# A change to a kernel

A Trainium2 kernel in raw Bass. Each change is traced through the code before it is run; then its result is given, and at the end why.

## The inputs

From the reference program:

~~~python
D_MODEL = 1024
BATCH = 1
SEQ = 256
DEPTH = 2
GRID_W = 64
CTX_LEN = 256
D_MIX = D_MODEL
EPS = 1e-6
LB_FLOOR = 1e-30
NEG_BIG = -1e4
A_HEADS = 4
A_HD = 64
A_WIDTH = A_HEADS * A_HD
CHUNK = 64
B_GROUPS = 4
B_WIDTH = D_MIX // 4
B_GW = B_WIDTH // B_GROUPS
POOL_WINDOWS = (2, 4, 8, 16)
C_HEADS = 8
C_KV_HEADS = 2
C_HD = 64
C_WIDTH = C_HEADS * C_HD
C_KV_WIDTH = C_KV_HEADS * C_HD
Q_BLOCK = 128
ROPE_THETA = 10000.0
N_EXPERTS = 16
N_GROUPS = 4
E_PER_GROUP = N_EXPERTS // N_GROUPS
TOP_K = 2
D_EXPERT = D_MODEL // 2
IN_SIZES = (A_WIDTH, A_WIDTH, A_WIDTH, A_WIDTH, A_WIDTH, B_WIDTH, C_WIDTH, C_KV_WIDTH, C_KV_WIDTH)
IN_COLS = 5 * A_WIDTH + B_WIDTH + C_WIDTH + 2 * C_KV_WIDTH
kernel_name = "hybrid_hgrn2_pool_gqa_grouped_moe_dit"
_drawn_inputs = setup_inputs
def setup_inputs(seed: int = 0) -> dict:
    key = jax.random.key(seed)
    ks = jax.random.split(key, 21)
    def nrm(k, shape, s):
        return jax.random.normal(k, shape, jnp.float32) * s
    return {
        "x": nrm(ks[0], (BATCH, SEQ, D_MODEL), 1.0),
        "c": nrm(ks[1], (BATCH, D_MODEL), 1.0),
        "ctx": nrm(ks[2], (BATCH, CTX_LEN, D_MODEL), 1.0),
        "c_ctx": nrm(ks[3], (D_MODEL,), 1.0),
        "w_mod": nrm(ks[4], (DEPTH, D_MODEL, 6 * D_MODEL), 0.5 * D_MODEL ** -0.5),
        "b_mod": nrm(ks[5], (DEPTH, 6 * D_MODEL), 0.02),
        "norm1_g": 1.0 + nrm(ks[6], (DEPTH, D_MODEL), 0.05),
        "norm2_g": 1.0 + nrm(ks[7], (DEPTH, D_MODEL), 0.05),
        "w_in": nrm(ks[8], (DEPTH, D_MODEL, IN_COLS), D_MODEL ** -0.5),
        "w_out": nrm(ks[9], (DEPTH, D_MIX, D_MODEL), D_MIX ** -0.5),
        "hgrn_lb": nrm(ks[10], (DEPTH, 2, A_WIDTH), 1.0),
        "hgrn_norm_g": 1.0 + nrm(ks[11], (DEPTH, A_HD), 0.05),
        "pool_w": nrm(ks[12], (DEPTH, B_GROUPS, B_GW, B_GW), B_GW ** -0.5),
        "pool_scale": 1.0 + nrm(ks[13], (DEPTH, B_WIDTH), 0.05),
        "q_norm_g": 1.0 + nrm(ks[14], (DEPTH, C_HD), 0.05),
        "k_norm_g": 1.0 + nrm(ks[15], (DEPTH, C_HD), 0.05),
        "router_w": nrm(ks[16], (D_MODEL, N_EXPERTS), D_MODEL ** -0.5),
        "router_b": nrm(ks[17], (N_EXPERTS,), 0.01),
        "moe_w_gate": nrm(ks[18], (DEPTH, N_EXPERTS, D_MODEL, D_EXPERT), D_MODEL ** -0.5),
        "moe_w_up": nrm(ks[19], (DEPTH, N_EXPERTS, D_MODEL, D_EXPERT), D_MODEL ** -0.5),
        "moe_w_down": nrm(ks[20], (DEPTH, N_EXPERTS, D_EXPERT, D_MODEL), D_EXPERT ** -0.5),
    }
def setup_inputs(seed=0):
    import zlib
    import numpy as np
    out = dict(_drawn_inputs(seed))
    spreads = {}
    factors = {'q_norm_g': 3.849,
     'k_norm_g': 8.0,
     'hgrn_lb': 3.827,
     'hgrn_norm_g': 3.914,
     'pool_scale': 3.199}
    for name, (base, spread) in spreads.items():
        noise = np.random.default_rng([zlib.crc32(name.encode()), seed]).standard_normal(out[name].shape)
        drawn = base * np.exp(spread * noise) if base else spread * noise
        out[name] = __import__('jax').numpy.asarray(drawn.astype(out[name].dtype))
    for name, factor in factors.items():
        out[name] = (out[name] * factor).astype(out[name].dtype)
    return out
~~~

## The kernel

This version passes the check below. Parts that the changes do not touch are left out, as marked.

~~~python
def build(nc, T, debug=None):
    import concourse.bass as bass
    from concourse import mybir
    from concourse.alu_op_type import AluOpType as ALU
    from contextlib import ExitStack
    f32, f32r, i32, u32, u8 = mybir.dt.float32, mybir.dt.float32r, mybir.dt.int32, mybir.dt.uint32, mybir.dt.uint8
    ACT, AX = mybir.ActivationFunctionType, mybir.AxisListType.X
    P = 128
    D = T["x"].shape[-1]
    SEQ, CTX = T["x"].shape[1], T["ctx"].shape[1]
    L = T["w_mod"].shape[0]
    KD = D // P
    HD = 64
    TT = SEQ + CTX
    NT = TT // P
    NE = T["router_w"].shape[1]
    NG = 4
    EG = NE // NG
    FE = T["moe_w_gate"].shape[-1]
    KF = FE // P
    CAP = TT
    EPS = 1e-6
    LEVELS = [1, 2, 4, 8, 16, 32, 64]
    SLAB = KD * 512
    NMOD, NIN, NWO = 6 * D // 512, 5, D // 512
    NSL = NMOD + NIN + NWO
    QK = 640
    NEG = -1e30
    ctx = ExitStack()
    with ctx:
        def sb(name, shape, dt=f32):
            return ctx.enter_context(nc.sbuf_tensor(name, shape, dt))
        def sem(name):
            return ctx.enter_context(nc.semaphore(name))
# ... lines 35 to 37 left out
        before = sb("before", [P, P])
# ... lines 39 to 52 left out
        offs = sb("offs", [P, NE + 4], i32)
        rconst = sb("rconst", [P, 2 * NE])[:]
        with ExitStack() as turn:
            tsb = lambda name, shape, dt=f32: turn.enter_context(nc.sbuf_tensor(name, shape, dt))
            ring = tsb("ring", [P, 2, SLAB])
            actT = tsb("actT", [P, KD, TT])
# ... lines 59 to 64 left out
        ps = [ctx.enter_context(nc.psum_tensor(f"bank{i}", [P, 512], f32)) for i in range(8)]
        X_s = nc.dram_tensor("expert_in", [2 * TT + CAP, D], f32).ap()
        Y_s = nc.dram_tensor("expert_out", [2 * TT + CAP, D], f32).ap()
        def cut(tensor, start):
            at = [start]
            def take(n):
                at[0] += n
                return tensor[:, at[0] - n:at[0]]
            return take
# ... lines 74 to 81 left out
        KG = [take(1024), take(1024)]
        QF = [take(1024), take(1024)]
        qk_same = take(1024)
        tots = [take(1024), take(1024)]
        KP = [take(1024).rearrange("p (c t) -> p c t", c=2) for _ in range(2)]
        QP = [take(2048).rearrange("p (c a t) -> p c a t", c=2, a=2) for _ in range(2)]
# ... lines 88 to 100 left out
        PT = take(1024).rearrange("p (b k) -> p b k", b=2)
# ... lines 102 to 105 left out
        ZW = 272
        take = cut(rows[:].rearrange("p a b -> p (a b)"), 0)
        Z = [take(4 * ZW).rearrange("p (c s t) -> p c s t", c=2, s=2) for _ in range(3)]
# ... lines 109 to 113 left out
        raw = [take(SLAB) for _ in range(3)]
# ... lines 115 to 117 left out
        y_e = take(D)
# ... lines 119 to 140 left out
        LONG_FROM = P
        UNITS = 6 * NE
        ORDER = [[2, 3, 0, 1], [3, 2, 1, 0]]
        def proj_groups(l):
            lat = range(tiles_of(l))
            return ([("cq", j) for j in lat] + [("ck", j) for j in range(NT)]
                    + [("q", 0), ("q", 1), ("f", (0, 0)), ("f", (0, 1)), ("f", (1, 0)), ("f", (1, 1))] + [("v", j) for j in range(NT)]
                    + [("b", 0), ("b", 1)] + [("g", j) for j in lat])
        def tiles_of(l):
            return NT if l == 0 else SEQ // P
        PROJ = [proj_groups(l) for l in range(L)]
        QK_NORM = [{8: 0, 11: 1, 14: 2, 16: 3}, {6: 0, 8: 1, 10: 2, 12: 3}]
        QK_TURN = [{12: 0, 15: 1, 18: 2, 21: 3}, {9: 0, 11: 1, 13: 2, 15: 3}]
        NCONST, NGAIN = 16 * 11, 8
        m_ = lambda l, a: [("m", l, s) for s in a]
        w_ = lambda k, l, a: [(k, l, s) for s in a]
        IN_ORDER = (3, 4, 0, 1, 2)
        RING = (m_(0, range(5)) + w_("i", 0, IN_ORDER) + m_(0, range(5, 11)) + w_("o", 0, range(NWO)) + m_(0, [11]) + m_(1, [0, 1, 2])
                + m_(1, range(3, 8)) + w_("i", 1, IN_ORDER) + m_(1, [8, 9]) + w_("o", 1, range(NWO)) + m_(1, [10, 11]))
        RING_LOOP = [RING.index(("m", 1, 3)), len(RING)]
        AMONG = [{5: 5, 11: 6, 17: 7, 24: 8}, {8: 8}]
        AFTER_ATTN = [9, 9]
        IN_STATES = [[10], []]
        ROUTER_MODS = [[(1, 0), (1, 1), (1, 2)], [(1, 10), (1, 11)]]
        def wanted_half(l, z, w, a):
            if l == 0:
                return z.rearrange("p (n a w) -> p n a w", a=2, w=w)[:, :, a, :]
            return z.rearrange("p (c t) -> p c t", c=2)[:, :, 0:SEQ].rearrange("p c (n a w) -> p c n a w", a=2, w=w)[:, :, :, a, :]
        def wanted_q(l, z, tot, w, a, b):
            if l == 0:
                nb = 1024 // (2 * w)
                return wanted_half(l, z, w, a), tot.rearrange("p (n a) -> p n a", a=2)[:, :, b:b + 1].broadcast_to([P, nb, w])
            nb = SEQ // (2 * w)
            t = tot.rearrange("p (c n) -> p c n", c=2)[:, :, 0:2 * nb].rearrange("p c (n a) -> p c n a", a=2)[:, :, :, b:b + 1]
            return wanted_half(l, z, w, a), t.broadcast_to([P, 2, nb, w])
        def lane(l, z, w, a):
            return z[:, :, 0:tiles_of(l) * P].rearrange("p c (n a w) -> p c n a w", a=2, w=w)[:, :, :, a, :]
        def used(key):
            return RING.index(key) + 1
        def mod_bank(l, s):
            return 6 + s % 2 if (l, s) in [(0, a) for a in range(5)] + [(1, a) for a in range(3, 8)] else 7
        def mod_free(l, s):
            m = NMOD * l + s
            return m - 1 if mod_bank(l, s) != mod_bank(*divmod(m - 1, NMOD)) else m
        PH = [2 * NT, 6 * NT]
        names = """consts x_in cond_in gains mod_ev condm wl0 wl1 slab_used mod_mm ht ht_ev sqs rstd_d rstd_p rows_d
        proj proj_a proj_d sgm kq_d qk_p qkt qkt_ev sc scmax sexp pnorm ptr pt_ev pv pv_ev
        zbuf bpool dp ymm ymix hq zeroed dg dg_ev lvcp lvup lvdn lvmm lvA kgt kgt_ev umm umask stv omm o_ev ogn rd_p otr omix wo wo_ev
        lg sig ohs posm slots_d scat xl0 xl1 xtr x_round x_rest gate silu up a_d atr a_round a_rest w_round w_rest down y_d y_a ystore moe_used
        gat comb out_s vstep astep pstep lbx lbd memz pres
        ginit repack xdone proj_x condx o_fin qk_d2 modb gnb comb_a comb_v comb_p xtr2""".split()
        S = {n: sem("s_" + n) for n in names}
        gats = [sem(f"s_gathered{i}") for i in range(NT)]
        LONG = [{n: sem(f"s_long{l}_{n}") for n in "x xT w xe gu silu a aT aTe y yh ye store".split()} for l in range(L)]
        ml = [sem(f"s_expert_slab{i}") for i in range(3)]
        class Eng:
            def __init__(self, eng):
                self.e, self.n = eng, {}
            def up(self, name, k=1):
                self.n[name] = self.n.get(name, 0) + k
                return self.n[name]
            def wait(self, name, value):
                self.e.wait_ge(S[name], value)
            def next(self, name, k=1):
                self.e.wait_ge(S[name], self.up(name, k))
            def lag(self, name, value):
                if value > 0:
                    self.e.wait_ge(S[name], value)
            def step(self, ins, name):
                ins.then_inc(S[name], 1)
                self.e.wait_ge(S[name], self.up(name))
        block = ctx.enter_context(nc.Block())
        def w_view(w, cols):
            return w[:, cols].rearrange("(p k) n -> p k n", k=KD)
        def long_lists(eng, l):
            n_max = eng.value_load(offs[0:1, NE + 2:NE + 3], min_val=0, max_val=TT)
            return eng.If(n_max > LONG_FROM)
        @block.sync
        def _(sp):
            E = Eng(sp)
            n = [0]
            def slabs(upto):
                while n[0] < upto:
                    kind, l, c = RING[n[0]]
                    width = 256 if (kind, c) == ("i", 4) else 512
                    cols = slice(512 * c, 512 * c + width)
                    if kind == "o":
                        src = T["w_out"][l][:, cols].rearrange("(k p) n -> p k n", p=P)
                    else:
                        src = w_view(T["w_mod" if kind == "m" else "w_in"][l], cols)
                    E.lag("slab_used", n[0] - 1)
                    if n[0] in (RING_LOOP[0], RING_LOOP[0] + 1):
                        E.wait("moe_used", UNITS + (1 if n[0] % 2 == 0 else 2))
                    sp.dma_start(ring[:, n[0] % 2, :].rearrange("p (k n) -> p k n", k=KD)[:, :, 0:width], src).then_inc(S[f"wl{n[0] % 2}"], 16)
                    n[0] += 1
            slabs(2)
            for a, src in enumerate((T["x"][0], T["ctx"][0])):
                sp.dma_start(x_sb[64 * a:64 * a + 64, :, :], src.rearrange("(i p) d -> p i d", p=64)).then_inc(S["x_in"], 16)
            for l in range(L):
                slabs(used(("o", l, NWO - 1)))
                wg, wu, wd = T["moe_w_gate"][l], T["moe_w_up"][l], T["moe_w_down"][l]
                def expert_slab(e, k):
                    w = (wg, wu, wd)[k]
                    kk = KF if k == 2 else KD
                    src = w[e] if isinstance(e, int) else w[bass.ds(e, 1)].rearrange("o a b -> (o a) b")
                    src = src.rearrange("(p k) n -> p (k n)", k=kk)
                    sp.dma_start(raw[k], src).then_inc(ml[k], 16)
                def expert_rows(e, u):
                    at = sp.value_load(offs[0:1, e:e + 1] if isinstance(e, int) else offs[0:1, bass.ds(e, 1)],
                                       min_val=0, max_val=2 * TT)
                    sp.dma_start(xe[:, u, :], X_s[bass.ds(at, P), :]).then_inc(S[f"xl{u}"], 16)
                if l == 0:
                    slabs(used(("m", l, 11)))
                E.wait("slab_used", used(("o", l, NWO - 1)))
                for k in range(3):
                    expert_slab(0, k)
                slabs(RING_LOOP[l])
                E.next("scat", 16 * 2 * (NT if l == 0 else SEQ // P))
                E.next("slots_d", 1)
                for u in range(2):
                    expert_rows(u, u)
                def next_expert(i, u):
                    for k in range(3):
                        sp.wait_ge(S["w_rest"], i * 12 + (UNITS * l + 6 * u + 2 * k + 2))
                        expert_slab(i * 2 + (u + 1), k)
                    sp.wait_ge(S["xtr2"], i * 2 + ((NE + 1) * l + u + 1))
                    expert_rows(i * 2 + (2 + u), u)
                with sp.Fori(0, NE // 2 - 1) as i:
                    for u in range(2):
                        next_expert(i, u)
                next_expert(NE // 2 - 1, 0)
                if l == 0:
                    slabs(RING_LOOP[0] + 2)
                E.wait("moe_used", (UNITS + 4) * (l + 1))
                E.wait("ystore", 16 * (NE * (l + 1) + 1))
                with long_lists(sp, l):
                    O, nj = LONG[l], tiles_of(l)
                    with sp.Fori(0, NE) as e:
                        for k in range(3):
                            w, kk = (wg, wu, wd)[k], KF if k == 2 else KD
                            src = w[bass.ds(e, 1)].rearrange("o a b -> (o a) b").rearrange("(p k) n -> p (k n)", k=kk)
                            sp.dma_start(raw[k], src).then_inc(O["w"], 16)
                        at = sp.value_load(offs[0:1, bass.ds(e, 1)], min_val=0, max_val=2 * nj * P)
                        for j in range(nj):
                            sp.dma_start(xe[:, 0, :], X_s[bass.ds(at + j * P, P), :]).then_inc(O["x"], 16)
                            sp.wait_ge(O["yh"], e * nj + (j + 1))
                            sp.wait_ge(O["ye"], e * nj + (j + 1))
                            sp.dma_start(Y_s[bass.ds(at + j * P, P), :], y_e).then_inc(O["store"], 16)
            for i in range(SEQ // P):
                E.wait("comb_p" if i % 2 else "comb", NT // 2 + 1)
                sp.dma_start(T["out"][0, i * P:(i + 1) * P, :], x_sb[:, 2 * i, :]).then_inc(S["out_s"], 16)
            E.wait("out_s", 16 * (SEQ // P))
        @block.gpsimd
        def _(pool):
            E = Eng(pool)
            g = nc.gpsimd
            def powr(dst, src, l_src, sem_out):
                E.step(g.tensor_tensor(dst, src, mhalf[:, 0:src.shape[-1]] if len(src.shape) == 2 else
                                       mhalf[:, 0:src.shape[1] * src.shape[2]].rearrange("p (a b) -> p a b", a=src.shape[1]),
                                       ALU.pow), sem_out)
            E.step(g.memset(mhalf, -0.5), "pstep")
            g.memset(pool_bd[:], 0.0).then_inc(S["memz"], 1)
            g.memset(ones[:], 1.0).then_inc(S["memz"], 1)
            g.memset(actT[:], 0.0).then_inc(S["memz"], 1)
            for l in range(L):
                nt2 = NT if l == 0 else SEQ // P
                E.next("rstd_d")
                powr(rstd[:, 0:NT], ss[:, 0:NT], None, "rstd_p")
                M = 8
                E.wait("ht", PH[l])
                for z in Z:
# ... lines 312 to 320 left out
                def finish(zsum, p0, c, half):
                    E.step(g.tensor_tensor(dv(p0, c), zsum[p0:p0 + 64, c, :, M - half:M - half + SEQ], ic(p0, c), ALU.mult), "pstep")
                    E.step(g.tensor_tensor(dv(p0, c), dv(p0, c), x0(p0, c), ALU.subtract), "dp")
# ... lines 324 to 367 left out
                    E.wait("ginit", 16)
                tiles = range(NT) if l == 0 else range(SEQ // P)
                for i in tiles:
                    for c in range(2):
                        g.indirect_dma_start(out=X_s, out_offset=bass.IndirectOffsetOnAxis(ap=idx[:, c, i:i + 1], axis=0),
                                             in_=rows[:, i, :], in_offset=None).then_inc(S["scat"], 16)
                E.wait("ystore", 16 * (NE * (l + 1) + 1))
                with long_lists(pool, l):
                    pool.wait_ge(LONG[l]["store"], 16 * NE * tiles_of(l))
                for i in tiles:
                    for c in range(2):
                        g.indirect_dma_start(out=yg[:, i, c, :], out_offset=None, in_=Y_s[0:2 * TT, :],
                                             in_offset=bass.IndirectOffsetOnAxis(ap=idx[:, c, i:i + 1], axis=0)
                                             ).then_inc(gats[i], 16)
                for i in tiles:
# ... lines 383 to 389 left out
        def _(pe):
            E = Eng(pe)
            mm, tr = nc.tensor.matmul, nc.tensor.transpose
            n = [0]
            def slab_in(key):
                assert RING[n[0]] == key
                s = n[0] % 2
                pe.wait_ge(S[f"wl{s}"], 16 * (n[0] // 2 + 1))
                n[0] += 1
                return ring[:, s, :].rearrange("p (k n) -> p k n", k=KD)
            def rows_transposed(i):
                for kk in range(2):
                    g_ = E.n.get("ht", 0)
                    E.lag("ht_ev", g_ - 1)
                    for k in range(4):
                        last = tr(ps[2 + g_ % 2][:, k * P:(k + 1) * P], rows[:, i, 4 * kk + k::KD], ident[:])
                    last.then_inc(S["ht"], 1)
                    E.up("ht")
            def mod_slab(l, s):
                if (l, s) in ((0, 0), (1, 4)):
                    E.next("condm")
                E.lag("mod_ev", mod_free(l, s))
                w = slab_in(("m", l, s))
                for k in range(KD):
                    last = mm(ps[mod_bank(l, s)][:], cmix[:, k, :], w[:, k, :], start=(k == 0), stop=(k == KD - 1))
                last.then_inc(S["slab_used"], 1)
            for l in range(L):
                nt2 = NT if l == 0 else SEQ // P
                for s in (range(5) if l == 0 else [7]):
                    mod_slab(l, s)
                if l == 0:
                    E.wait("consts", NCONST)
                    E.wait("memz", 3)
                for i in range(NT):
                    E.next("rows_d")
# ... lines 425 to 427 left out
                def proj(out, k, lhsT, rhs):
                    return mm(out, lhsT, rhs, start=(k == 0), stop=(k == KD - 1))
                def group():
                    b = 4 + E.n.get("proj", 0) % 4
                    E.lag("proj_d", E.n.get("proj", 0) - 3)
                    E.up("proj")
                    return ps[b]
                def qk_turned(j):
                    E.next("qk_d2")
                    g_ = E.n.get("qkt", 0)
                    E.lag("qkt_ev", g_ - 1)
                    for c in range(4 if j < nt2 else 0):
                        tr(ps[g_ % 2][:, c * P:(c + 1) * P], qkr[:, j % 2, c * P:(c + 1) * P], ident[:])
                    tr(ps[2 + g_ % 2][:, 0:P], qkr[:, j % 2, 4 * P:5 * P], ident[:]).then_inc(S["qkt"], 1)
                    E.up("qkt")
# ... lines 443 to 461 left out
                            pe.sem_inc(S["slab_used"], 1)
# ... lines 463 to 468 left out
                def scores(u):
                    j, h = units[u]
                    a = 64 * (h // 4)
                    g_ = E.n.get("sc", 0)
                    E.lag("sexp", g_ - 2)
                    keys = slice(0, TT) if j < SEQ // P else slice(SEQ, TT)
                    nk = keys.stop - keys.start
                    mm(ps[g_ % 3][:, 0:nk], qT[a:a + 64, h % 4, j * P:(j + 1) * P], kT[a:a + 64, keys],
                       start=True, stop=True).then_inc(S["sc"], 1)
                    E.up("sc")
                def values(u):
                    j, h = units[u]
                    kt = range(NT) if j < SEQ // P else range(SEQ // P, NT)
                    E.next("pnorm")
                    g_ = E.n.get("ptr", 0)
                    E.lag("pt_ev", g_ - 1)
                    for m, _ in enumerate(kt):
                        last = tr(ps[3 + g_ % 2][:, m * P:(m + 1) * P], Pb[:, g_ % 4, m * P:(m + 1) * P], ident[:])
                    last.then_inc(S["ptr"], 1)
                    E.up("ptr")
                    return g_, kt
                def outv(u, g_, kt):
                    j, h = units[u]
                    E.next("pt_ev")
                    E.lag("pv_ev", g_ - 1)
                    for m, t_ in enumerate(kt):
                        last = mm(ps[5 + g_ % 2][0:64, 0:P], qkv[:, t_, QK + 64 * (h // 4):QK + 64 * (h // 4) + 64],
                                  PT[:, g_ % 2, m * P:(m + 1) * P], start=(m == 0), stop=(m == len(kt) - 1))
                    last.then_inc(S["pv"], 1)
                    E.up("pv")
# ... lines 499 to 582 left out
                    pe.sem_inc(S["slab_used"], 1)
# ... lines 584 to 586 left out
                def logits(i):
                    E.wait("ht_ev", E.n["ht"] - 2 * (nt2 - 1 - i) if i == nt2 - 1 else E.n["ht"] - 2)
                    for k in range(KD):
                        last = mm(ps[4][:, i * NE:(i + 1) * NE], actT[:, k, i * P:(i + 1) * P], rw[:, k, :],
                                  start=(k == 0), stop=(k == KD - 1))
                    return last
# ... lines 593 to 612 left out
                def x_transposed(u, h):
                    for k in range(4 * h, 4 * h + 4):
                        last = tr(ps[X0 + h][:, (k % 4) * P:(k % 4 + 1) * P], xe[:, u, k::KD], ident[:])
                    last.then_inc(S["xtr2" if h else "xtr"], 1)
# ... lines 617 to 620 left out
                def half_slab(i, u, m, banks, act2, kk):
                    pe.wait_ge(S["w_rest"], i * 12 + (UNITS * l + 6 * u + m + 1))
                    w = split[:, (6 * u + m) % 4].rearrange("p a (k n) -> p a k n", k=kk // 2)
                    for h, bank in enumerate(banks):
                        for k in range(kk // 2):
                            ka = m % 2 * (kk // 2) + k
                            for a, b in ((0, 0), (0, 1), (1, 0)):
                                last = mm(ps[bank][:], act2[:, a, ka, :], w[:, b, k, 512 * h:512 * h + 512],
                                          start=(ka == 0 and a + b == 0), stop=(ka == kk - 1 and a == 1))
                    last.then_inc(S["moe_used"], 1)
                with pe.Fori(0, NE // 2) as i:
                    for u in range(2):
                        pe.wait_ge(S["x_rest"], i * 4 + (2 * b17 + 2 * u + 2))
                        for m in range(4):
                            half_slab(i, u, m, (GB,) if m < 2 else (UB,), xs, KD)
# ... lines 636 to 639 left out
                        x_transposed(1 - u, 0)
                        pe.wait_ge(S["a_d"], i * 2 + (b16 + u + 1))
                        for k in range(KF):
                            last = tr(ps[AB][:, k * P:(k + 1) * P], act_e[:, k::KF], ident[:])
                        last.then_inc(S["atr"], 1)
                        x_transposed(1 - u, 1)
                        pe.wait_ge(S["a_rest"], i * 2 + (b16 + u + 1))
                        pe.wait_ge(S["y_d"], i * 2 + (b17 + u + 1))
                        pe.wait_ge(S["y_a"], i * 2 + (b17 + u + 1))
                        for m in (4, 5):
                            half_slab(i, u, m, (D0, D1), acs, KF)
                E.wait("y_d", b17 + NE + 1)
                E.wait("y_a", b17 + NE + 1)
                E.wait("x_rest", 2 * (b17 + NE + 1))
                with long_lists(pe, l):
                    O, nj = LONG[l], tiles_of(l)
# ... lines 656 to 685 left out
        def _(act):
            E = Eng(act)
            A = nc.scalar.activation
            def copy(o, i):
                return A(o, i, ACT.Copy)
            def bias(l, a, b):
                act.dma_start(mod[:, a:b, :].rearrange("p a n -> p (a n)"),
                              T["b_mod"][l:l + 1, a * D:b * D].broadcast_to([P, (b - a) * D])).then_inc(S["modb"], 16)
            def norm_gain(l, name, halves=(0, 1)):
                for h in halves:
                    dst = gn_half_1 if (name, h) == ("norm1_g", 1) else gn_half[h]
                    act.dma_start(dst, T[name][l:l + 1, 512 * h:512 * h + 512].broadcast_to([P, 512])).then_inc(S["gnb"], 16)
            def gains(l):
                act.dma_start(gain_qk[:, 0, :], T["q_norm_g"][l:l + 1, :].broadcast_to([P, HD])).then_inc(S["gains"], 16)
                act.dma_start(gain_qk[:, 1, :], T["k_norm_g"][l:l + 1, :].broadcast_to([P, HD])).then_inc(S["gains"], 16)
                act.dma_start(gain_o[:], T["hgrn_norm_g"][l:l + 1, :].broadcast_to([P, HD])).then_inc(S["gains"], 16)
                for gi in range(4):
                    a = 64 * (gi % 2)
                    act.dma_start(pool_bd[a:a + 64, gi // 2, a:a + 64], T["pool_w"][l, gi]).then_inc(S["gains"], 16)
                act.dma_start(pool_sc[:], T["pool_scale_cols"][l]).then_inc(S["gains"], 16)
# ... lines 706 to 708 left out
            E.step(A(cond[:], cond[:], ACT.Silu), "condx")
            bias(0, 0, 2)
            act.dma_start(gn[:, 0, :], T["norm1_g"][0:1, :].broadcast_to([P, D])).then_inc(S["modb"], 16)
            act.dma_start(ident[:], T["k_ident"]).then_inc(S["consts"], 16)
# ... lines 713 to 720 left out
            for l_ in range(2):
                act.dma_start(lbr[:, l_, :], T["hgrn_lb_cols"][l_]).then_inc(S["consts"], 16)
            E.wait("memz", 3)
            gains(0)
            act.dma_start(X_s[2 * TT:2 * TT + CAP, :].rearrange("(a p) d -> p a d", p=P),
                          actT[:].rearrange("p k t -> p (k t)")[:, 0:4 * D].rearrange("p (a d) -> p a d", a=4)).then_inc(S["ginit"], 16)
            act.dma_start(Y_s[0:P, 0:64], actT[:, 0, 0:64]).then_inc(S["ystore"], 16)
            E.wait("slab_used", 2)
            bias(0, 2, 6)
            E.next("lbd")
            E.step(A(lbe[:, 0:8], lbe[:, 0:8], ACT.Exp), "lbx")
            E.wait("ginit", 16)
            E.wait("ystore", 16)
            for l in range(L):
                nt2 = NT if l == 0 else SEQ // P
                E.wait("x_in", 32)
                def squares(tiles, ts, jb):
                    for i in range(tiles):
                        if l:
                            E.wait("comb_p" if i % 2 else "comb", i // 2 + 1)
                        E.step(A(jb, x_sb[:, ts[i], :], ACT.Square, accum_out=ss[:, i:i + 1]), "sqs")
                squares(NT, range(NT), junk2 if l else junk[:, 0, :])
                def ht_evac(n, mixed):
                    for _ in range(n):
                        for kk in range(2):
# ... lines 746 to 748 left out
                            if mixed:
                                dst = actT[:].rearrange("p k (s t) -> p (k s) t", s=2)[:, 8 * kk:8 * kk + 8, 64 * i:64 * i + 64]
                                src = ps[2 + g_ % 2][:].rearrange("p (a t) -> p a t", t=64)
                            else:
                                dst = actT[:, 4 * kk:4 * kk + 4, i * P:(i + 1) * P]
                                src = ps[2 + g_ % 2][:].rearrange("p (a t) -> p a t", t=P)
                            E.step(copy(dst, src), "ht_ev")
                        htile[0] += 1
                htile = [0]
                if l:
                    bias(1, 5, 6)
                ht_evac(NT, True)
                norm_gain(l, "norm2_g")
                def qk_out(j):
                    g_ = E.n.get("qkt", 0)
                    E.next("qkt")
                    if j < nt2:
                        E.step(copy(qT[:, :, j * P:(j + 1) * P], ps[g_ % 2][:].rearrange("p (c t) -> p c t", c=4)), "astep")
                    E.step(copy(kT[:, j * P:(j + 1) * P], ps[2 + g_ % 2][:, 0:P]), "qkt_ev")
# ... lines 768 to 812 left out
                for v, w in enumerate(LEVELS):
                    if v >= 2:
                        E.wait("lvmm", len(LEVELS) * NT * l + nt2 * (v - 1))
                    for z, done in ((1, "lvup"), (0, "lvdn")):
                        qf, kg = (y.rearrange("p (c t) -> p c t", c=2) for y in (QF[z], KG[z]))
                        for a in range(2):
                            if v and a == 0:
                                E.wait(done, 3 * (len(LEVELS) * l + v - 1) + 1)
                            hs = slice(64 * a, 64 * a + 64)
                            copy(lane(l, QP[v % 2][hs, :, a, :], w, 1 - z), lane(l, qf[hs], w, 1 - z)).then_inc(S["lvcp"], 1)
                        if v:
# ... lines 824 to 831 left out
                for j in range(nt2):
                    E.next("otr")
                    dst = actT[:, 0:2, :]
                    if l == 0:
                        s_, i0 = j // 2, 2 * (j % 2)
                        dst = dst.rearrange("p c (i s t) -> p c i s t", i=4, s=2)[:, :, i0:i0 + 2, s_, :]
                        src = ps[4 + j][:, 0:256].rearrange("p (c i t) -> p c i t", c=2, i=2)
                    else:
                        dst = dst[:, :, j * P:(j + 1) * P]
                        src = ps[4 + j][:, 0:256].rearrange("p (c t) -> p c t", c=2)
                    E.step(copy(dst, src), "omix")
                for i in range(nt2):
                    E.next("xdone")
# ... lines 845 to 848 left out
                    norm_gain(1, "norm1_g", (0,))
                E.next("lg")
                E.step(A(rtmp[:, 0:nt2 * NE], ps[4][:, 0:nt2 * NE], ACT.Sigmoid), "sig")
                GB, UB, AB, X0, X1, D0, D1 = 0, 1, 2, 3, 4, 5, 6
                b17, b16 = (NE + 1) * l, NE * l
                def w_rounded(i, u, m):
                    act.wait_ge(ml[m // 2], i * 32 + 16 * (b16 + u + 1))
                    act.wait_ge(S["moe_used"], i * 12 + ((UNITS + 4) * l + 6 * u + m + 1))
                    copy(split[:, (6 * u + m) % 4, 0, :], raw[m // 2][:, m % 2 * (SLAB // 2):(m % 2 + 1) * (SLAB // 2)]
                         ).then_inc(S["w_round"], 1)
                E.wait("slab_used", RING_LOOP[l])
                for m in range(2):
                    w_rounded(0, 0, m)
                E.wait("scat", 16 * 2 * (NT if l == 0 else NT + SEQ // P))
                if l == 0:
                    bias(1, 2, 5)
                    E.wait("gnb", 48)
                    norm_gain(1, "norm1_g", (1,))
                    gains(1)
                def x_rounded(i, u, h):
                    act.wait_ge(S["xtr2" if h else "xtr"], i * 2 + (b17 + u + 1))
                    copy(xs[:, 0, 4 * h:4 * h + 4, :], ps[X0 + h][:].rearrange("p (k s) -> p k s", k=4)).then_inc(S["x_round"], 1)
                def expert_act(i, u, more):
                    for m in (2, 3):
                        w_rounded(i, u, m)
                    act.wait_ge(S["moe_used"], i * 12 + ((UNITS + 4) * l + 6 * u + 6))
                    A(sgl, ps[GB][:], ACT.Silu).then_inc(S["silu"], 1)
                    for m in (4, 5):
                        w_rounded(i, u, m)
                    x_rounded(i, u + 1, 0)
                    act.wait_ge(S["atr"], i * 2 + (b16 + u + 1))
                    copy(acs[:, 0], ps[AB][:].rearrange("p (k s) -> p k s", k=KF)).then_inc(S["a_round"], 1)
                    x_rounded(i, u + 1, 1)
                    if more:
                        for m in range(2):
                            w_rounded(i, u + 1, m)
                    act.wait_ge(S["moe_used"], i * 12 + ((UNITS + 4) * l + 6 * u + 10))
                    act.wait_ge(S["ystore"], i * 32 + 16 * (b16 + u + 1))
                    copy(y_e[:, 0:512], ps[D0][:]).then_inc(S["y_a"], 1)
                    act.wait_ge(S["y_a"], i * 2 + (b17 + u + 2))
                    act.wait_ge(S["y_d"], i * 2 + (b17 + u + 2))
                    at = act.value_load(offs[0:1, bass.ds(i * 2 + u, 1)], min_val=0, max_val=2 * TT)
                    act.dma_start(Y_s[bass.ds(at, P), :], y_e).then_inc(S["ystore"], 16)
                for h in range(2):
                    x_rounded(0, 0, h)
                act.sem_inc(S["y_a"], 1)
                with act.Fori(0, NE // 2 - 1) as i:
                    for u in range(2):
                        expert_act(i, u, True)
                for u in range(2):
                    expert_act(NE // 2 - 1, u, u == 0)
                with long_lists(act, l):
                    O, nj = LONG[l], tiles_of(l)
                    with act.Fori(0, NE) as e:
                        for j in range(nj):
                            act.wait_ge(O["gu"], e * nj + (j + 1))
# ... lines 905 to 909 left out
        def _(dve):
            E = Eng(dve)
            v = nc.vector
            def st(ins):
                E.step(ins, "vstep")
            def tt(o, a, b, op, name="vstep"):
                E.step(v.tensor_tensor(o, a, b, op), name)
            def conditioning(a, c, name="vstep"):
                E.step(v.tensor_copy(cmix[:, :, 64 * a:64 * a + 64], cond[:, c, :].unsqueeze(2).broadcast_to([P, KD, 64])), name)
            def mod_out(l, s):
# ... lines 920 to 925 left out
                if s == 8:
                    E.wait("gnb", 32 + 64 * l)
                E.wait("slab_used", used(("m", l, s)))
                dst = mod[:, seg, 512 * half:512 * half + 512]
                tt(dst, ps[mod_bank(l, s)][:], dst, ALU.add, "mod_ev")
# ... lines 931 to 954 left out
            for l in range(L):
# ... lines 956 to 959 left out
                def norm_rows(n, ts, seg):
                    E.next("sqs", n)
                    E.step(v.tensor_scalar(ss[:, 0:n], ss[:, 0:n], 1.0 / D, EPS, ALU.mult, ALU.add), "rstd_d")
                    E.next("rstd_p")
                    for i in range(n):
                        st(v.scalar_tensor_tensor(out=rows[:, i, :], in0=x_sb[:, ts[i], :], scalar=rstd[:, i:i + 1],
                                                  in1=mod[:, seg + 1, :], op0=ALU.mult, op1=ALU.mult))
                        tt(rows[:, i, :], rows[:, i, :], mod[:, seg, :], ALU.add, "rows_d")
# ... lines 968 to 970 left out
                def qk_stats():
                    tt(sqk, qkv[:, :, 0:QK], qkv[:, :, 0:QK], ALU.mult)
                    st(v.tensor_reduce(ssq, sqk.rearrange("p j (h d) -> p j h d", d=HD), AX, ALU.add))
                    E.step(v.tensor_scalar(ssq, ssq, 1.0 / HD, EPS, ALU.mult, ALU.add), "kq_d")
# ... lines 975 to 1034 left out
                def mixcols(k, a, j):
                    o = actT[a:a + 64, k, :]
                    if l == 0:
                        return o.rearrange("p (i s t) -> p i s t", i=4, s=2)[:, 2 * (j % 2):2 * (j % 2) + 2, j // 2, :]
                    return o[:, j * P:(j + 1) * P]
# ... lines 1040 to 1139 left out
                R = cut(rtmp, 0)
# ... lines 1141 to 1149 left out
                tt(r3(sel, NE), r3(scs, NE), rb[:].unsqueeze(1).broadcast_to([P, nt2, NE]), ALU.add)
                def first_max(dst, src, groups, n, top, tmp, red):
                    st(v.tensor_reduce(top, r3(src, n), AX, ALU.max))
                    tt(r3(tmp, n), r3(src, n), bc(top, groups, n), ALU.is_equal)
                    tt(r3(tmp, n), r3(tmp, n), rconst[:, 0:n].unsqueeze(1).broadcast_to([P, groups, n]) if n == NE else
                       rconst[:, NE - n:NE].unsqueeze(1).broadcast_to([P, groups, n]), ALU.mult)
                    st(v.tensor_reduce(red, r3(tmp, n), AX, ALU.max))
                    tt(r3(dst, n), r3(tmp, n), bc(red, groups, n), ALU.is_equal)
# ... lines 1158 to 1194 left out
                st(v.tensor_reduce(m16[:, 0:1], cnt, AX, ALU.max))
                st(v.tensor_copy(offs[:, NE + 2:NE + 3], m16[:, 0:1]))
                E.step(v.tensor_copy(offs[:, 0:NE + 2], ca[:, 0:NE + 2]), "slots_d")
                GB, UB, AB, X0, X1, D0, D1 = 0, 1, 2, 3, 4, 5, 6
                b17, b16 = (NE + 1) * l, NE * l
                for m in ROUTER_MODS[l][1:]:
                    mod_out(*m)
                def w_rest(i, u, m):
                    dve.wait_ge(S["w_round"], i * 12 + (UNITS * l + 6 * u + m + 1))
                    pl = (6 * u + m) % 4
                    v.tensor_tensor(split[:, pl, 1, :], raw[m // 2][:, m % 2 * (SLAB // 2):(m % 2 + 1) * (SLAB // 2)],
                                    split[:, pl, 0, :].bitcast(f32), ALU.subtract).then_inc(S["w_rest"], 1)
                def x_rest(i, u, h):
                    dve.wait_ge(S["x_round"], i * 4 + (2 * b17 + 2 * u + h + 1))
                    v.tensor_tensor(xs[:, 1, 4 * h:4 * h + 4, :], ps[X0 + h][:].rearrange("p (k s) -> p k s", k=4),
                                    xs[:, 0, 4 * h:4 * h + 4, :].bitcast(f32), ALU.subtract).then_inc(S["x_rest"], 1)
                def expert_dve(i, u, more):
                    for m in (2, 3, 4):
                        w_rest(i, u, m)
                    dve.wait_ge(S["moe_used"], i * 12 + ((UNITS + 4) * l + 6 * u + 8))
                    dve.wait_ge(S["silu"], i * 2 + (b16 + u + 1))
                    v.tensor_tensor(act_e, sgl, ps[UB][:], ALU.mult).then_inc(S["a_d"], 1)
                    x_rest(i, u + 1, 0)
                    dve.wait_ge(S["a_round"], i * 2 + (b16 + u + 1))
                    v.tensor_tensor(acs[:, 1], ps[AB][:].rearrange("p (k s) -> p k s", k=KF), acs[:, 0].bitcast(f32),
                                    ALU.subtract).then_inc(S["a_rest"], 1)
                    w_rest(i, u, 5)
                    x_rest(i, u + 1, 1)
                    if more:
                        for m in range(2):
                            w_rest(i, u + 1, m)
                    dve.wait_ge(S["moe_used"], i * 12 + ((UNITS + 4) * l + 6 * u + 10))
                    dve.wait_ge(S["ystore"], i * 32 + 16 * (b16 + u + 1))
                    v.tensor_copy(y_e[:, 512:1024], ps[D1][:]).then_inc(S["y_d"], 1)
                for m in range(2):
                    w_rest(0, 0, m)
                for h in range(2):
                    x_rest(0, 0, h)
                dve.sem_inc(S["y_d"], 1)
                with dve.Fori(0, NE // 2 - 1) as i:
                    for u in range(2):
                        expert_dve(i, u, True)
                for u in range(2):
                    expert_dve(NE // 2 - 1, u, u == 0)
                with long_lists(dve, l):
                    O, nj = LONG[l], tiles_of(l)
                    with dve.Fori(0, NE) as e:
                        for j in range(nj):
                            dve.wait_ge(O["xT"], e * nj + (j + 1))
# ... lines 1244 to 1249 left out
                            dve.wait_ge(O["y"], e * nj + (j + 1))
                            v.tensor_copy(y_e[:, 0:512], ps[D0][:]).then_inc(O["yh"], 1)
                            v.tensor_copy(y_e[:, 512:1024], ps[D1][:]).then_inc(O["ye"], 1)
                            dve.wait_ge(O["store"], e * (16 * nj) + 16 * (j + 1))
                for i in range(nt2):
# ... lines 1255 to 1270 left out
    before = (p[:, None] < p[None, :]).astype(np.float32)
# ... lines 1272 to 1286 left out
def kernel(**inputs):
# ... lines 1288 to 1299 left out
    for name, a in named.items():
        a = _np.ascontiguousarray(a)
        arrays["in_" + name] = a
        T[name] = nc.dram_tensor("in_" + name, a.shape, _mybir.dt.from_np(a.dtype), kind="ExternalInput").ap()
    T["out"] = nc.dram_tensor("out_latent", inputs["x"].shape, _mybir.dt.float32, kind="ExternalOutput").ap()
# ... lines 1305 to 1308 left out
~~~

## The check

Each version is built for the chip and then run in the instruction-level simulator with its race detector on. The run must end, and the outputs must be finite and agree with the reference within bounds. A version can fail by a data race, a semaphore race, a deadlock, NaN or inf, wrong values, a read of memory that it has not written, or a refusal by the build. The simulator fills memory that was never written with NaN and refuses most reads of bytes that still belong to an earlier tile.

## Change 1, to the kernel above

~~~diff
--- before.py
+++ after.py
@@ -192,7 +192,7 @@
         S = {n: sem("s_" + n) for n in names}
         gats = [sem(f"s_gathered{i}") for i in range(NT)]
         LONG = [{n: sem(f"s_long{l}_{n}") for n in "x xT w xe gu silu a aT aTe y yh ye store".split()} for l in range(L)]
-        ml = [sem(f"s_expert_slab{i}") for i in range(3)]
+        ml = [sem(f"s_expert_slab{i}") for i in range(6)]
         class Eng:
             def __init__(self, eng):
                 self.e, self.n = eng, {}
@@ -239,12 +239,14 @@
             for l in range(L):
                 slabs(used(("o", l, NWO - 1)))
                 wg, wu, wd = T["moe_w_gate"][l], T["moe_w_up"][l], T["moe_w_down"][l]
-                def expert_slab(e, k):
+                def expert_slab(e, m):
+                    k = m // 2
                     w = (wg, wu, wd)[k]
                     kk = KF if k == 2 else KD
                     src = w[e] if isinstance(e, int) else w[bass.ds(e, 1)].rearrange("o a b -> (o a) b")
                     src = src.rearrange("(p k) n -> p (k n)", k=kk)
-                    sp.dma_start(raw[k], src).then_inc(ml[k], 16)
+                    h = slice(m % 2 * (SLAB // 2), (m % 2 + 1) * (SLAB // 2))
+                    sp.dma_start(raw[k][:, h], src[:, h]).then_inc(ml[m], 16)
                 def expert_rows(e, u):
                     at = sp.value_load(offs[0:1, e:e + 1] if isinstance(e, int) else offs[0:1, bass.ds(e, 1)],
                                        min_val=0, max_val=2 * TT)
@@ -252,17 +254,17 @@
                 if l == 0:
                     slabs(used(("m", l, 11)))
                 E.wait("slab_used", used(("o", l, NWO - 1)))
-                for k in range(3):
-                    expert_slab(0, k)
+                for m in range(6):
+                    expert_slab(0, m)
                 slabs(RING_LOOP[l])
                 E.next("scat", 16 * 2 * (NT if l == 0 else SEQ // P))
                 E.next("slots_d", 1)
                 for u in range(2):
                     expert_rows(u, u)
                 def next_expert(i, u):
-                    for k in range(3):
-                        sp.wait_ge(S["w_rest"], i * 12 + (UNITS * l + 6 * u + 2 * k + 2))
-                        expert_slab(i * 2 + (u + 1), k)
+                    for m in range(6):
+                        sp.wait_ge(S["w_rest"], i * 12 + (UNITS * l + 6 * u + m + 1))
+                        expert_slab(i * 2 + (u + 1), m)
                     sp.wait_ge(S["xtr2"], i * 2 + ((NE + 1) * l + u + 1))
                     expert_rows(i * 2 + (2 + u), u)
                 with sp.Fori(0, NE // 2 - 1) as i:
@@ -302,6 +304,8 @@
             g.memset(pool_bd[:], 0.0).then_inc(S["memz"], 1)
             g.memset(ones[:], 1.0).then_inc(S["memz"], 1)
             g.memset(actT[:], 0.0).then_inc(S["memz"], 1)
+            E.wait("memz", 3)
+            g.dma_start(Y_s[0:P, 0:64], actT[:, 0, 0:64]).then_inc(S["ystore"], 16)
             for l in range(L):
                 nt2 = NT if l == 0 else SEQ // P
                 E.next("rstd_d")
@@ -371,6 +375,11 @@
                     for c in range(2):
                         g.indirect_dma_start(out=X_s, out_offset=bass.IndirectOffsetOnAxis(ap=idx[:, c, i:i + 1], axis=0),
                                              in_=rows[:, i, :], in_offset=None).then_inc(S["scat"], 16)
+                with pool.Fori(0, NE) as e:
+                    pool.wait_ge(S["y_a"], e + ((NE + 1) * l + 2))
+                    pool.wait_ge(S["y_d"], e + ((NE + 1) * l + 2))
+                    at = pool.value_load(offs[0:1, bass.ds(e, 1)], min_val=0, max_val=2 * TT)
+                    pool.dma_start(Y_s[bass.ds(at, P), :], y_e).then_inc(S["ystore"], 16)
                 E.wait("ystore", 16 * (NE * (l + 1) + 1))
                 with long_lists(pool, l):
                     pool.wait_ge(LONG[l]["store"], 16 * NE * tiles_of(l))
@@ -724,9 +733,6 @@
             gains(0)
             act.dma_start(X_s[2 * TT:2 * TT + CAP, :].rearrange("(a p) d -> p a d", p=P),
                           actT[:].rearrange("p k t -> p (k t)")[:, 0:4 * D].rearrange("p (a d) -> p a d", a=4)).then_inc(S["ginit"], 16)
-            act.dma_start(Y_s[0:P, 0:64], actT[:, 0, 0:64]).then_inc(S["ystore"], 16)
-            E.wait("slab_used", 2)
-            bias(0, 2, 6)
             E.next("lbd")
             E.step(A(lbe[:, 0:8], lbe[:, 0:8], ACT.Exp), "lbx")
             E.wait("ginit", 16)
@@ -852,7 +858,7 @@
                 GB, UB, AB, X0, X1, D0, D1 = 0, 1, 2, 3, 4, 5, 6
                 b17, b16 = (NE + 1) * l, NE * l
                 def w_rounded(i, u, m):
-                    act.wait_ge(ml[m // 2], i * 32 + 16 * (b16 + u + 1))
+                    act.wait_ge(ml[m], i * 32 + 16 * (b16 + u + 1))
                     act.wait_ge(S["moe_used"], i * 12 + ((UNITS + 4) * l + 6 * u + m + 1))
                     copy(split[:, (6 * u + m) % 4, 0, :], raw[m // 2][:, m % 2 * (SLAB // 2):(m % 2 + 1) * (SLAB // 2)]
                          ).then_inc(S["w_round"], 1)
@@ -869,12 +875,11 @@
                     act.wait_ge(S["xtr2" if h else "xtr"], i * 2 + (b17 + u + 1))
                     copy(xs[:, 0, 4 * h:4 * h + 4, :], ps[X0 + h][:].rearrange("p (k s) -> p k s", k=4)).then_inc(S["x_round"], 1)
                 def expert_act(i, u, more):
-                    for m in (2, 3):
+                    for m in (2, 3, 4):
                         w_rounded(i, u, m)
                     act.wait_ge(S["moe_used"], i * 12 + ((UNITS + 4) * l + 6 * u + 6))
                     A(sgl, ps[GB][:], ACT.Silu).then_inc(S["silu"], 1)
-                    for m in (4, 5):
-                        w_rounded(i, u, m)
+                    w_rounded(i, u, 5)
                     x_rounded(i, u + 1, 0)
                     act.wait_ge(S["atr"], i * 2 + (b16 + u + 1))
                     copy(acs[:, 0], ps[AB][:].rearrange("p (k s) -> p k s", k=KF)).then_inc(S["a_round"], 1)
@@ -885,10 +890,6 @@
                     act.wait_ge(S["moe_used"], i * 12 + ((UNITS + 4) * l + 6 * u + 10))
                     act.wait_ge(S["ystore"], i * 32 + 16 * (b16 + u + 1))
                     copy(y_e[:, 0:512], ps[D0][:]).then_inc(S["y_a"], 1)
-                    act.wait_ge(S["y_a"], i * 2 + (b17 + u + 2))
-                    act.wait_ge(S["y_d"], i * 2 + (b17 + u + 2))
-                    at = act.value_load(offs[0:1, bass.ds(i * 2 + u, 1)], min_val=0, max_val=2 * TT)
-                    act.dma_start(Y_s[bass.ds(at, P), :], y_e).then_inc(S["ystore"], 16)
                 for h in range(2):
                     x_rounded(0, 0, h)
                 act.sem_inc(S["y_a"], 1)
@@ -1209,7 +1210,7 @@
                     v.tensor_tensor(xs[:, 1, 4 * h:4 * h + 4, :], ps[X0 + h][:].rearrange("p (k s) -> p k s", k=4),
                                     xs[:, 0, 4 * h:4 * h + 4, :].bitcast(f32), ALU.subtract).then_inc(S["x_rest"], 1)
                 def expert_dve(i, u, more):
-                    for m in (2, 3, 4):
+                    for m in (2, 3, 4, 5):
                         w_rest(i, u, m)
                     dve.wait_ge(S["moe_used"], i * 12 + ((UNITS + 4) * l + 6 * u + 8))
                     dve.wait_ge(S["silu"], i * 2 + (b16 + u + 1))
@@ -1218,7 +1219,6 @@
                     dve.wait_ge(S["a_round"], i * 2 + (b16 + u + 1))
                     v.tensor_tensor(acs[:, 1], ps[AB][:].rearrange("p (k s) -> p k s", k=KF), acs[:, 0].bitcast(f32),
                                     ALU.subtract).then_inc(S["a_rest"], 1)
-                    w_rest(i, u, 5)
                     x_rest(i, u + 1, 1)
                     if more:
                         for m in range(2):
~~~

### Trace

**Step 1. The hunks, in order.**
- `ml` grows from 3 to 6 semaphores.
- SP `expert_slab(e, m)` loads half of `raw[m // 2]` and increments `ml[m]`. `next_expert` loops over six halves, waiting on `w_rest`.
- Pool gains a wait on `memz`, the seed DMA into `Y_s[0:P, 0:64]`, and a `Fori` of 16 trips that stores `y_e` to `Y_s` and increments `ystore`.
- ACT loses the seed DMA, and also `E.wait("slab_used", 2)` and `bias(0, 2, 6)`, which touch `mod[:, 2:6, :]` and semaphore `modb`.
- ACT `w_rounded` waits on `ml[m]`; unit 4 moves ahead of `Silu`.
- ACT loses the `y_e` store and its two waits.
- DVE `w_rest` unit 5 moves ahead of `a_d`.

**Step 2. Half slabs.** SLAB = 8*512 = 4096, so the halves are 0:2048 and 2048:4096. For k = 2, KF = 4 and n = 1024, and the row is again 4096. `src[:, h]` and `raw[k][:, h]` are both [128, 2048]. Each `ml[m]` gets 16 per expert. For l = 0, `w_rounded(0, 0, m)` waits 16; at i = 3, u = 1 it waits 96 + 32 = 128, expert 7; for expert 15 (i = 7, u = 1) it waits 224 + 32 = 256. Layer 1 adds 16*b16 = 256. One DMA per semaphore is in flight: the next load of half m waits for `w_rest` to reach i*12 + 6u + m + 1, and that `w_rest` follows the `w_round` which followed the earlier `ml[m]` count. Both readers of the half, ACT's copy and DVE's subtraction, are finished by that count. Closed by the `w_rest` wait.

**Step 3. Semaphore count.** The names list holds 107, `gats` 4, `LONG` 26, `ml` 6: 143 in all. The Trainium skill's overview page gives 256 per core. Closed.

**Step 4. Rounding order: does moving units 4 and 5 make a cycle?** For u = 0, unit 4 waits `moe_used` 5. The threshold for a unit m is m + 1, while the long-term offset `UNITS + 4` fits a head start of four for the four planes. Unit 4 then needs unit 0 consumed, and unit 0's products need only its own `w_rest`, earlier units and `x_rest`. `Silu` needs 6, that is units 0 and 1 consumed. Unit 5 needs 6 as well. DVE's `w_rest` of unit 5 waits for ACT's copy of unit 5, which waits only on `moe_used` 6 and `ml[5]`; PE reaches that with units 0 and 1. DVE then waits 8, units 2 and 3, whose `w_rest` calls are already issued. PE later waits on `a_d`, which follows. No cycle. Closed.

**Step 5. The moved store.** Is `y_e` read by the DMA before both halves are written? Pool's trip e waits `y_a` and `y_d` at e + 17l + 2. Each starts a layer with a `sem_inc` of 1, so expert 0 gives 2, expert 7 gives 9, expert 15 gives 17; layer 1 starts at 19. Both counts match. ACT and DVE wait `ystore` at i*32 + 16*(b16 + u + 1) before overwriting: 16 for expert 0 (the seed), 256 for expert 15 of layer 0. The store of expert e brings `ystore` to 16*(e + 2), so only one store is open at a time. The next expert's row store follows ACT's and DVE's `ystore` waits, which keeps overlapping `Y_s` rows ordered. `offs` is written by DVE before `y_d` rises. A plain f32 copy on Pool's queue is legal. Closed by the two `pool.wait_ge` lines.

**Step 6. The moved seed.** Pool waits `memz` 3 and reads `actT` after its memset. ACT still has `E.wait("ystore", 16)` ahead of the layer loop, so its later writes to `actT` follow the read. Closed by that line.

**Step 7. The removed bias: who now writes `mod[:, 2:6, :]` for layer 0?** The deleted block held more than the moved seed. The printed calls that remain are `bias(0, 0, 2)`, which writes segments 0 and 1; `bias(1, 2, 5)` after the `scat` wait of layer 0; and `bias(1, 5, 6)` in layer 1. The diff adds no `bias` call anywhere. The later calls carry layer 1's row of `b_mod` and cannot stand in for layer 0's.

The consumer is printed: `dst = mod[:, seg, 512 * half:512 * half + 512]` and `tt(dst, ps[mod_bank(l, s)][:], dst, ALU.add, "mod_ev")`. Each segment is two slabs of 512, so slab 4 starts segment 2 and slabs 4 to 11 of layer 0 need segments 2 to 5. PE computes slabs 0 to 4 first, in `for s in (range(5) if l == 0 else [7])`. So the bias is missing for slab 4 and all after it.

**Step 8. What is met first, the read or a wait?** Part of `mod_out` is left out, and the exact `modb` value it waits for is not visible. The `bias` DMA is on ACT's queue and completes by incrementing `modb` by 16; DVE reads those bytes. The DMA page of the Trainium skill says that data is known to have landed only when the full increment has arrived. No printed later ACT line waits on `modb`. The passing version therefore has to order DVE's read of segments 2 to 5 by a `modb` value that includes this DMA: printed increments are 16 from `bias(0, 0, 2)`, 16 from `gn`, and 16 from the removed call, hence 48.

Now only 32 arrive from the printed start-up lines. The next printed `modb` increment, `bias(1, 2, 5)`, is issued by ACT after `E.wait("scat", 16 * 2 * NT)` in layer 0. That needs Pool's scatter of layer 0, which needs the router on DVE, which follows norm 2 and hence segments 3 and 4 of `mod`. DVE would stand at the `modb` wait while ACT waits further on for DVE: a circle.

**Step 9. Could another increment fill the count?** ACT lines 768 to 812 and 845 to 848 are partly left out and may hold `bias(1, 0, 2)`, since no printed line loads segments 0 and 1 for layer 1. If that came before DVE's need of 48, DVE would pass and add to unwritten `mod`, giving a refused read. But slab 4 is among the first five slabs, before PE's `rows_d` loop, and segments 0 and 1 of layer 0 are needed by `norm_rows` first, so a reload that early is unlikely. If `mod_out(0, 4)` stands with the first five, ACT is then blocked in `ht_evac`, for `ht` needs `rows_d` from DVE. The position of that call on DVE is in omitted lines.

**Step 10. Weighing.** The half slabs, the reordered units and the moved stores close. The removed `bias(0, 2, 6)` is a fault on every schedule: either DVE waits for ever on a `modb` count that lost its 16, or it reads never-written `mod`. The wait sits before the read, so a hang is the forecast; an unwritten read or NaN is the alternative.

Verdict before the run: it deadlocks (chance of passing: 2 in 100).

### Result

The version deadlocked.

~~~text
DeadlockException: Deadlock detected!
simulate(): machine quiescent with 7 timeline(s) still parked — deadlock:
  Core 0: PE waits for DVE, DVE waits for ACT, ACT waits for PE.
  The program has branches, so an instruction said to be still to come may never run.
  Core 0: PE is stuck at I-1196 (EventSemaphore, just before kernel.py:438): s_mod_ev (Sem104) is 4 and must be >= 5. DVE I-5422 (TensorTensor, kernel.py:917) would add 1, but comes 1 instruction after I-5421, where DVE is stuck; 19 more instructions would add to it.
  Core 0: DVE is stuck at I-5421 (EventSemaphore, just before kernel.py:917): s_modb (Sem201) is 32 and must be >= 48. ACT I-4135 (DMACopy, kernel.py:701) would add 16, but comes 64 instructions after I-4034, where ACT is stuck; 2 more instructions would add to it.
  Core 0: ACT is stuck at I-4034 (Activation, kernel.py:699): s_proj (Sem116) is 0 and must be >= 1. PE I-1204 (Matmult, kernel.py:438) would add 1, but comes 8 instructions after I-1196, where PE is stuck; 43 more instructions would add to it.
  Core 0: SP is stuck at I-67 (DMACopy, kernel.py:234): s_slab_used (Sem108) is 5 and must be >= 6. PE I-1230 (EventSemaphore, just before kernel.py:438) would add 1, but comes 33 instructions after I-1196, where PE is stuck; 32 more instructions would add to it.
  Core 0: PL is stuck at I-685 (TensorTensor, kernel.py:300): s_kq_d (Sem120) is 0 and must be >= 1. DVE I-5453 (TensorScalarPtr, kernel.py:975) would add 1, but comes 13 instructions after I-5421, where DVE is stuck; 1 more instruction would add to it.
~~~

## Trying a fix

Steps 7 and 8 found it: DVE I-5421 sees `s_modb` at 32 and needs 48, the missing 16 being the deleted `bias(0, 2, 6)`. PE's `s_mod_ev` 4 of 5 and ACT's `s_proj` 0 of 1 follow. The repair must restore that load on ACT, with its `slab_used` wait.

~~~diff
--- before.py
+++ after.py
@@ -734,4 +734,6 @@
             act.dma_start(X_s[2 * TT:2 * TT + CAP, :].rearrange("(a p) d -> p a d", p=P),
                           actT[:].rearrange("p k t -> p (k t)")[:, 0:4 * D].rearrange("p (a d) -> p a d", a=4)).then_inc(S["ginit"], 16)
+            E.wait("slab_used", 2)
+            bias(0, 2, 6)
             E.next("lbd")
             E.step(A(lbe[:, 0:8], lbe[:, 0:8], ACT.Exp), "lbx")
~~~

`modb` again reaches 16 + 16 + 16 = 48, and segments 2 to 5 receive layer 0's bias before DVE adds slab 4. The `slab_used` wait of 2 is met by PE's first two slabs, which need nothing from this DMA. The seed stays on Pool. The remaining risk is what the hang hid: Pool's loop with its register-held address, the six `ml` counts and the early units 4 and 5. Their counts and orderings close on paper, so a pass is likely. Chance of passing: 90 in 100.

The patched version passed the check.

The run confirms that the restored load cures the fault. The moved store, half slabs and early units passed with it, though none alone, and the patched version was not run on a chip. "with its `slab_used` wait" asks for more than the fault needs: in the printed lines that wait only holds the load and ACT's later work behind PE's first two slabs. "must restore that load on ACT" is also too strict: another queue that can issue a plain DMA could carry the load, with a semaphore of its own that DVE waits for and DVE's `modb` counts from 48 on lowered by 16, if it were issued before any wait there that depends on the blocked DVE work. No other printed place needs mending.

## Why change 1 failed

The rule is that every DMA whose `modb` increment a DVE wait counts must be issued, and on its issuing engine it must stand ahead of any wait that depends on the DVE work behind that DVE wait. Before the change, `bias(0, 2, 6)` stood ahead of ACT's layer loop and kept to it. A chip would hang too, since the code leaves the wait unsatisfiable; the Trainium skill's page on debugging hangs lists unsatisfiable semaphore waits as a cause.

The trace in hindsight. The forecast was right, and step 8 decided it.

Step 9 has a conditional branch that the run did not take: "ACT is then blocked in `ht_evac`, for `ht` needs `rows_d` from DVE". ACT was parked later, at a projection copy, and PE was already past its `rows_d` loop. That branch rested on left-out lines, as did step 8's router chain and the `modb` threshold. The threshold of 48 is in the messages. The circle they report closes before the scatter: ACT waits for PE's `s_proj`, PE for DVE's `s_mod_ev`, and DVE for `s_modb`.

The result settles the doubt in steps 9 and 10 between a hang and an unwritten read: DVE never passed the wait. The patched version keeps the half slabs, moved store, moved seed and reordered units, and its pass agrees with steps 2 to 6; 107 + 4 + 26 + 6 = 143 recounts.

To carry over. When a block is moved to another engine, account for each deleted line separately: for every deleted DMA, find who now writes its bytes and recount its semaphore against the waits that remain.
